# A change to a kernel

A Trainium2 kernel in Tile. Each change is traced through the code before it is run; then its result is given, and at the end why.

## The inputs

From the reference program:

~~~python
D_MODEL = 2048
BATCH = 1
SEQ = 256
DEPTH = 1
FOX_HEADS = 8
FOX_HEAD_DIM = 128
FOX_WIDTH = FOX_HEADS * FOX_HEAD_DIM
NSA_HEADS = 8
NSA_KV_GROUPS = 2
NSA_HPG = NSA_HEADS // NSA_KV_GROUPS
NSA_QK_DIM = 192
NSA_V_DIM = 128
NSA_WIDTH = NSA_HEADS * NSA_V_DIM
CMP_BLOCK = 32
CMP_STRIDE = 16
CMP_HIDDEN = 256
SEL_BLOCK = 64
SEL_TOPK = 16
SEL_LOCAL = 2
FORCE_SCORE = 1.0e4
WINDOW = 512
Q_BLOCK = 128
SEL_Q_CHUNK = 32
KV_K = NSA_KV_GROUPS * NSA_QK_DIM
KV_V = NSA_KV_GROUPS * NSA_V_DIM
D_FF = -(-(8 * D_MODEL) // (3 * 256)) * 256
RMS_EPS = 1e-6
IN_SPLITS = (FOX_WIDTH, FOX_WIDTH, FOX_WIDTH, FOX_HEADS,
             NSA_HEADS * NSA_QK_DIM, KV_K, KV_V, KV_K, KV_V, KV_K, KV_V,
             3 * NSA_HEADS, D_MODEL, D_MODEL)
D_IN = sum(IN_SPLITS)
kernel_name = "hybrid_fox_nsa_gated_parallel_block"
_drawn_inputs = setup_inputs
def setup_inputs(seed: int = 0) -> dict:
    key = jax.random.key(seed)
    ks = jax.random.split(key, 24)
    f32 = jnp.float32
    L = DEPTH
    def nrm(k, shape, fan_in):
        return jax.random.normal(k, shape, f32) * fan_in ** -0.5
    def gain(k, shape):
        return 1.0 + 0.02 * jax.random.normal(k, shape, f32)
    return {
        "x": jax.random.normal(ks[0], (BATCH, SEQ, D_MODEL), f32),
        "norm_attn": gain(ks[1], (L, D_MODEL)),
        "w_in": nrm(ks[2], (L, D_MODEL, D_IN), D_MODEL),
        "fox_f_bias": 3.0 + 0.1 * jax.random.normal(ks[3], (L, FOX_HEADS), f32),
        "fox_q_gain": gain(ks[4], (L, FOX_HEAD_DIM)),
        "fox_k_gain": gain(ks[5], (L, FOX_HEAD_DIM)),
        "nsa_q_gain": gain(ks[6], (L, NSA_QK_DIM)),
        "nsa_kc_gain": gain(ks[7], (L, NSA_QK_DIM)),
        "nsa_ks_gain": gain(ks[8], (L, NSA_QK_DIM)),
        "nsa_kw_gain": gain(ks[9], (L, NSA_QK_DIM)),
        "cmp_pe_k": 0.02 * jax.random.normal(ks[10], (L, CMP_BLOCK, NSA_QK_DIM), f32),
        "cmp_w1_k": nrm(ks[11], (L, CMP_BLOCK * NSA_QK_DIM, CMP_HIDDEN), CMP_BLOCK * NSA_QK_DIM),
        "cmp_w2_k": nrm(ks[12], (L, CMP_HIDDEN, NSA_QK_DIM), CMP_HIDDEN),
        "cmp_pe_v": 0.02 * jax.random.normal(ks[13], (L, CMP_BLOCK, NSA_V_DIM), f32),
        "cmp_w1_v": nrm(ks[14], (L, CMP_BLOCK * NSA_V_DIM, CMP_HIDDEN), CMP_BLOCK * NSA_V_DIM),
        "cmp_w2_v": nrm(ks[15], (L, CMP_HIDDEN, NSA_V_DIM), CMP_HIDDEN),
        "w_up_fox": nrm(ks[16], (L, FOX_WIDTH, D_MODEL), FOX_WIDTH),
        "w_up_nsa": nrm(ks[17], (L, NSA_WIDTH, D_MODEL), NSA_WIDTH),
        "w_out": nrm(ks[18], (L, D_MODEL, D_MODEL), D_MODEL),
        "norm_ffn": gain(ks[19], (L, D_MODEL)),
        "w_ffn_gate": nrm(ks[20], (L, D_MODEL, D_FF), D_MODEL),
        "w_ffn_up": nrm(ks[21], (L, D_MODEL, D_FF), D_MODEL),
        "w_ffn_down": nrm(ks[22], (L, D_FF, D_MODEL), D_FF),
    }
def setup_inputs(seed=0):
    import zlib
    import numpy as np
    out = dict(_drawn_inputs(seed))
    spreads = {}
    factors = {'norm_attn': 6.419,
     'fox_f_bias': 4.567,
     'fox_q_gain': 8.0,
     'fox_k_gain': 8.0,
     'nsa_q_gain': 8.0,
     'nsa_kc_gain': 8.0,
     'nsa_ks_gain': 8.0,
     'nsa_kw_gain': 8.0,
     'cmp_pe_k': 8.0,
     'cmp_pe_v': 43.274,
     'norm_ffn': 4.047}
    for name, (base, spread) in spreads.items():
        noise = np.random.default_rng([zlib.crc32(name.encode()), seed]).standard_normal(out[name].shape)
        drawn = base * np.exp(spread * noise) if base else spread * noise
        out[name] = __import__('jax').numpy.asarray(drawn.astype(out[name].dtype))
    for name, factor in factors.items():
        out[name] = (out[name] * factor).astype(out[name].dtype)
    return out
~~~

## The kernel

This version passes the check below. Parts that the changes do not touch are left out, as marked.

~~~python
from contextlib import ExitStack
import concourse.bass as bass
import concourse.tile as tile
from concourse import mybir
from concourse.masks import make_identity
from concourse._compat import with_exitstack
F32 = mybir.dt.float32
F32R = mybir.dt.float32r
AF = mybir.ActivationFunctionType
ALU = mybir.AluOpType
AX = mybir.AxisListType
P = 128
D = 2048
KB = D // P
T = 256
NT = T // P
# ... lines 17 to 19 left out
FH, FD = 8, 128
NH, DK, DV = 8, 192, 128
# ... lines 22 to 25 left out
RAW_BUFS, SPLIT_BUFS = 5, 4
LOAD_AHEAD, SPLIT_AHEAD = 8, 3
class Chunk:
    def __init__(self, src, nkb, n, mm, pre=None, done=None, need=None):
        self.src, self.nkb, self.n, self.mm = src, nkb, n, mm
        self.pre, self.done, self.need = pre, done, need
        self.raw = self.hi = self.lo = None
class Task:
    def __init__(self, gen):
        self.gen, self.wait, self.over = gen, 0, False
    def step(self):
        try:
            self.wait = next(self.gen) or 1
# ... lines 39 to 41 left out
def hybrid_block(ctx: ExitStack, tc: tile.TileContext, x, norm_attn, w_in, fox_f_bias,
# ... lines 43 to 46 left out
    (x, norm_attn, w_in, fox_f_bias, fox_q_gain, fox_k_gain, nsa_q_gain, nsa_kc_gain,
     nsa_ks_gain, nsa_kw_gain, cmp_pe_k, cmp_w1_k, cmp_w2_k, cmp_pe_v, cmp_w1_v, cmp_w2_v,
     w_up_fox, w_up_nsa, w_out, norm_ffn, w_ffn_gate, w_ffn_up, w_ffn_down, out) = (
        a[0] for a in (
            x, norm_attn, w_in, fox_f_bias, fox_q_gain, fox_k_gain, nsa_q_gain, nsa_kc_gain,
# ... lines 52 to 61 stand in the diff
    uid = [0]
# ... lines 63 to 76 stand in the diff
    vec = work.tile([46, P], F32, tag="pt", name="vec", bufs=2)
    nc.vector.memset(vec, 0.0)
    pek = work.tile([16, 384], F32, tag="p3", name="pek", bufs=2)
    pev = work.tile([32, P], F32, tag="p3", name="pev", bufs=2)
    fbias = const.tile([P, FH], F32, name="fbias")
    def load_vectors():
# ... lines 83 to 86 left out
        for j, g in enumerate((nsa_q_gain, nsa_kc_gain, nsa_ks_gain, nsa_kw_gain)):
            nc.sync.dma_start(vec[34 + j:35 + j, :], row(g[0:P]))
            for o in (0, DK - P):
                nc.sync.dma_start(vec[38 + j:39 + j, o:o + DK - P], row(g[P:DK]))
        nc.sync.dma_start(pek, cmp_pe_k.rearrange("(j i) d -> j (i d)", i=2))
        nc.sync.dma_start(pev, cmp_pe_v)
# ... lines 93 to 99 stand in the diff
    def spawn(gen):
        tk = Task(gen)
        tasks.append(tk)
        return tk
# ... lines 104 to 108 left out
    def slot():
        left = 2
        for tk in list(tasks):
            if tk.over:
                continue
            tk.wait -= 1
            if tk.wait <= 0 and left:
                tk.step()
                left -= 1
        tasks[:] = [tk for tk in tasks if not tk.over]
    def load(ch):
        ch.raw = wpool.tile([P, 1024], F32, tag="raw", name=nm("raw"), bufs=RAW_BUFS)
        eng = nc.scalar if ch is stream[0] else nc.sync
# ... lines 122 to 128 stand in the diff
        hi = wpool.tile([P, 1024], F32R, tag="hi", name=nm("hi"), bufs=SPLIT_BUFS)
        lo = wpool.tile([P, 1024], F32R, tag="lo", name=nm("lo"), bufs=SPLIT_BUFS)
        nc.scalar.activation(hi[:, :m], ch.raw[:, :m], AF.Copy)
        nc.vector.tensor_tensor(lo[:, :m], ch.raw[:, :m], hi[:, :m].bitcast(F32), op=ALU.subtract)
        ch.hi = hi[:, :m].rearrange("p (k n) -> p k n", k=ch.nkb)
        ch.lo = lo[:, :m].rearrange("p (k n) -> p k n", k=ch.nkb)
    def gemm(src, c0, n, nkb, stat, done, need=None, sizes=None):
        accs = []
        res = []
        kb1 = 0
        for w in sizes or [2] * (nkb // 2):
            kb0, kb1 = kb1, kb1 + w
            first, last = kb0 == 0, kb1 == nkb
            def pre(first=first):
                if first:
                    accs.extend(bank("acc") for _ in range(NT))
            def mm(ch, kb0=kb0, w=w, first=first, last=last):
                def one(t, j):
                    kb = kb0 + j
                    h, l = stat(kb, t, 0), stat(kb, t, 1)
                    o = accs[t][:, :n]
                    nc.tensor.matmul(o, h, ch.hi[:, j], start=first and j == 0, stop=False)
                    nc.tensor.matmul(o, h, ch.lo[:, j], start=False, stop=False)
                    nc.tensor.matmul(o, l, ch.hi[:, j], start=False, stop=last and j == w - 1)
                if last:
                    for t in range(NT):
                        for j in range(w):
                            one(t, j)
                else:
                    for j in range(w):
                        for t in range(NT):
                            one(t, j)
            fin = (lambda: done(accs)) if last else None
# ... lines 162 to 178 stand in the diff
            d = base[:, o:o + n]
            nc.gpsimd.iota(d, pattern=[[st_, n]], base=b, channel_multiplier=-1,
                           allow_small_or_imprecise_dtypes=True)
# ... lines 182 to 194 left out
    tp = bank("tp")
    for _ in range(12):
        nc.tensor.transpose(tp[:, 0:P], ident, ident)
    tp = bank("tp")
    nc.tensor.transpose(tp[:, 0:16], vna, ident[:16, :16])
    nc.vector.tensor_copy(vecT[:, 0:16], tp[:, 0:16])
    def vectors():
        tp = bank("tp")
# ... lines 203 to 207 left out
    def stat_of(tiles):
        return lambda kb, t, part: tiles[kb // 4][:, part, kb % 4, t * P:(t + 1) * P]
    def transpose_gain(dst, srcs, q, gcol):
        for k in range(4):
            b = bank("tp")[:, :T]
            c = q * 512 + k * P
            for t in range(NT):
                nc.tensor.transpose(b[:, t * P:(t + 1) * P], srcs[t][:, c:c + P], ident)
            g = vecT[:, gcol + q * 4 + k:gcol + q * 4 + k + 1]
            nc.scalar.activation(dst[:, 0, k], b, AF.Copy, scale=g)
            nc.vector.scalar_tensor_tensor(dst[:, 1, k], b, g, dst[:, 0, k].bitcast(F32),
                                           op0=ALU.mult, op1=ALU.subtract)
    def transpose_plain(dst, srcs):
        for t in range(NT):
            b = bank("tp")
            for j in range(4):
                nc.tensor.transpose(b[:, j * P:(j + 1) * P], srcs[t][:, j * P:(j + 1) * P], ident)
            b3 = b.rearrange("p (k c) -> p k c", k=4)
            hi = dst[:, 0, :, t * P:(t + 1) * P]
            nc.scalar.activation(hi, b3, AF.Copy)
            nc.vector.tensor_tensor(dst[:, 1, :, t * P:(t + 1) * P], b3, hi.bitcast(F32), op=ALU.subtract)
# ... lines 229 to 243 stand in the diff
                if t:
                    row_ssq(ss[:, 4 + q:5 + q], xs)
                else:
                    junk = wk([P, 512], "qs", 4)
                    nc.vector.tensor_tensor_reduce(out=junk, in0=xs, in1=xs, scale=1.0, scalar=0.0, op0=ALU.mult,
# ... lines 249 to 255 stand in the diff
        vectors()
        yield 3
        constants()
    spawn(x_norm())
# ... lines 260 to 276 stand in the diff
            nc.vector.tensor_scalar(cf[:, sl], r[:, sl], rx[:, t:t + 1], float(scale), op0=ALU.mult, op1=ALU.mult)
            q = wk([P, 512], "qs", 4)
            src = accs[t][:, c0:c0 + nh * dk].rearrange("p (h d) -> p h d", h=nh)
            q3 = q.rearrange("p (h d) -> p h d", d=P if dk == P else 2 * P)[:, :nh]
            nc.vector.tensor_tensor(q3[:, :, 0:dk], src, cf[:, sl].unsqueeze(2).to_broadcast([P, nh, dk]), op=ALU.mult)
# ... lines 282 to 288 left out
    def fox_qk(accs, dst, h0, scale, gcol):
        qs = yield from head_norm(accs, 0, 4, FD, scale)
# ... lines 291 to 308 left out
        nc.scalar.activation(da, a, AF.Copy, scale=vecT[:, VNA:VNA + 1])
        nc.scalar.activation(db, b, AF.Copy, scale=g)
# ... lines 311 to 314 left out
        ah, al, bh, bl = (k[:, groups, c:c + n] for k in (kah, kal, kbh, kbl[0:64]))
        nc.scalar.activation(ah, a, AF.Copy, scale=ga_)
        nc.scalar.activation(bh, b, AF.Copy, scale=gb_)
        nc.vector.scalar_tensor_tensor(al, a, ga_, ah.bitcast(F32), op0=ALU.mult, op1=ALU.subtract)
        nc.vector.scalar_tensor_tensor(bl, b[0:64], gb_[0:64], bh[0:64].bitcast(F32),
                                       op0=ALU.mult, op1=ALU.subtract)
    def nsa_qk(accs, c0, nh, scale, store):
        qs = yield from head_norm(accs, c0, nh, DK, scale)
# ... lines 323 to 339 left out
    vsw = const.tile([P, NT, 2, 2, DV], F32, name="vsw")
    vhl = const.tile([P, 2, 2, 2, DV], F32R, name="vhl")
    def v_split(j):
# ... lines 343 to 349 stand in the diff
            ext = tok[:, t, 640:896].rearrange("p (g d) -> p g d", g=2)
            put("v", ext[:, :, 0:64], g3[:, :, P:DK], t)
            put("v", ext[:, :, 64:P], g3[:, :, 0:64], t)
        st["xa", 0] = spawn(build_xa_k())
    def kv2(accs):
        tok = st["tok"]
# ... lines 356 to 375 left out
        nc.scalar.activation(e, e, AF.Exp, scale=-1.0)
# ... lines 377 to 387 left out
    def tok_transpose(y):
        tok, tT = st["tok"], st["tT"]
        b = bank("tp")
        for g in range(2):
            for t in range(NT):
                c = (g * DK, 640 + g * P, g * DK + 64, 384 + g * P)[y]
                nc.tensor.transpose(b[:, (g * 2 + t) * P:(g * 2 + t + 1) * P], tok[:, t, c:c + P], ident)
# ... lines 395 to 401 stand in the diff
        xa = st["xa_t"]
        for a in range(2):
            raw = wk([P, 8, 3, 30], "p3", 2)
            for g in range(2):
                for y, lo, hi, par in ((0, 0, P, 0), (1, 0, 64, 0), (1, 64, P, 1), (2, 0, P, 1)):
                    src = tT[lo:hi, y, g].rearrange("p (n j i) -> p j n i", j=8, i=2)[:, :, a:a + 15, par]
                    pe = vecT[lo:hi, VPK + 16 * y + 8 * a:VPK + 16 * y + 8 * a + 8]
# ... lines 409 to 415 stand in the diff
            xa[a] = xt
            yield 1
    def build_xa_v():
        yield 1
# ... lines 420 to 426 stand in the diff
                src = tT[:, 3, g].rearrange("p (n i) -> p i n", i=16)[:, :, a:a + 15]
                pe = vecT[:, VPV + 16 * a:VPV + 16 * a + 16]
                nc.vector.tensor_tensor(raw[:, :, g * 15:(g + 1) * 15], src,
                                        pe.unsqueeze(2).to_broadcast([P, 16, 15]), op=ALU.add)
            sl = slice(16 * a, 16 * a + 16)
# ... lines 432 to 436 left out
    def cmp_chunks():
        res = []
        for which, w1, nkb in ((0, cmp_w1_k, 48), (1, cmp_w1_v, 32)):
            for kb0 in range(0, nkb, 4):
                def mm(ch, which=which, kb0=kb0):
                    xt = st["xa_t"][2] if which else st["xa_t"][kb0 // 24]
# ... lines 443 to 451 left out
                last = kb0 + 4 == nkb
                fin = (lambda which=which: st.__setitem__(("cmp", which), spawn(cmp_finish(which)))) if last else None
# ... lines 454 to 461 left out
    def cmp_finish(which):
# ... lines 463 to 466 left out
        hs = wk([P, 2, 60], "qs", 4)
        nc.scalar.activation(hs.rearrange("p c n -> p (c n)"), b[:, 0:120], AF.Copy)
        pre = wk([P, 2, 30], "cs", 4)
        nc.vector.tensor_tensor(pre, hs[:, :, 0:30], hs[:, :, 30:60], op=ALU.add)
        e = wk([P, 2, 30], "cs", 4)
        nc.scalar.activation(e, pre, AF.Exp, scale=-1.0)
# ... lines 473 to 475 left out
        hid = wk([P, 2, 30], "cs", 4)
        nc.vector.tensor_tensor(hid, pre, rc, op=ALU.mult)
        w2 = cmp_w2_v if which else cmp_w2_k
        nd = DV if which else DK
# ... lines 480 to 482 left out
        if which:
# ... lines 484 to 489 left out
            nc.scalar.activation(vcg[:NCB, 0], b3, AF.Copy)
            nc.vector.tensor_tensor(vcg[:NCB, 1], b3, vcg[:NCB, 0].bitcast(F32), op=ALU.subtract)
            return
# ... lines 493 to 499 stand in the diff
        nc.scalar.activation(junk[:30, :DK], kn[:30, :DK], AF.Square, accum_out=ss[:30, 0:1])
        nc.vector.tensor_scalar(ss[:30, 1:2], ss[:30, 0:1], 1.0 / DK, EPS, op0=ALU.mult, op1=ALU.add)
        nc.gpsimd.tensor_tensor(ss[:30, 2:3], ss[:30, 1:2], nhalf[:30, 0:1], op=ALU.pow)
        nc.vector.tensor_scalar(kn[:30, :DK], kn[:30, :DK], ss[:30, 2:3], None, op0=ALU.mult)
# ... lines 504 to 510 left out
    def fox_decay(srcs):
# ... lines 512 to 517 left out
        nc.scalar.activation(u, az, AF.Exp, scale=-1.0)
# ... lines 519 to 524 left out
        s2 = wk([P, NT, FH], "fd", 8)
        nc.vector.tensor_tensor(s2, s, s, op=ALU.mult)
# ... lines 527 to 544 left out
        nct = wk([FH, T], "qs", 4)
        nc.vector.tensor_scalar(nct, b[:FH, 0:T], -1.0, None, op0=ALU.mult)
        nc.vector.tensor_copy(cq.rearrange("p t h -> p (t h)"), b[:, 256:272])
        yield 1
# ... lines 549 to 555 stand in the diff
        mx = wk([P, 6], "mx", 4)
        sm = wk([P, 6], "mx", 4)
        for j, (s, b, o) in enumerate(parts):
            nc.vector.tensor_tensor_reduce(out=o, in0=s, in1=b, scale=-1.0, scalar=3.0e38, op0=ALU.add,
# ... lines 560 to 564 left out
        if coef is not None:
            nc.vector.tensor_tensor(rc[:, :n], rc[:, :n], coef, op=ALU.mult)
        for j, (s, b, o) in enumerate(parts):
            nc.vector.tensor_scalar(o, o, rc[:, j:j + 1], None, op0=ALU.mult)
    def put_oT(dst, h, o):
        nc.scalar.activation(dst[0][:, h], o[:, :T], AF.Copy)
# ... lines 571 to 577 stand in the diff
            if h >= 0:
                o = bank("O")
                nc.tensor.matmul(o[:, 0:T], v[:, 0, h * FD:(h + 1) * FD], pt[h][:, 0:T], start=True, stop=False)
                nc.tensor.matmul(o[:, P:T], v[:, 1, h * FD:(h + 1) * FD], pt[h][:, T:384], start=False, stop=True)
                put_oT(oT, h, o)
# ... lines 583 to 590 left out
            if h < FH:
# ... lines 592 to 598 left out
                nc.tensor.matmul(sc[:, P:384], qT[:, h, P:T], kT[:, h, 0:T], start=True, stop=True)
                pb[h] = wk([P, 768], "p3", 2)
                softmax_parts([(sc[:, P:384], bf[:, P:384], pb[h][:, P:384]),
                               (sc[:, 0:P], bf[:, 0:P], pb[h][:, 0:P])], None)
# ... lines 603 to 609 stand in the diff
            nc.scalar.activation(q[:, 0], qa[:, h], AF.Copy)
            nc.vector.tensor_tensor(q[:, 1], qa[:, h], q[:, 0].bitcast(F32), op=ALU.subtract)
        q_split(0)
        yield 1
        for s in range(NH + 2):
# ... lines 615 to 677 left out
                               (sc[0][:, 256:271], bf[:, 527:542], p[:, 784:799])], gsw[:, h])
            yield 1 if s else 3
# ... lines 680 to 700 stand in the diff
                accs, c0, 2, DK ** -0.5, lambda t, a, b: put_q(h0, a, b, t))))
        return done
    sx = stat_of(xT)
    def proj(c0, n, done, **kw):
        return gemm(w_in, c0, n, KB, sx, done, **kw)
    stream = []
    stream += proj(OFF_KC, 512, kv1, sizes=[1, 1] + [2] * 7) + proj(OFF_KC + 512, 512, kv2)
    mid = []
# ... lines 709 to 716 left out
    def start_fox(fv_done):
        def done(accs):
            fv_done(accs)
            for tk in st["qk"] + [st["decay"]]:
                finish(tk)
            st["fox"] = spawn(fox_attention())
# ... lines 723 to 726 left out
    for i, ch in enumerate(mid):
        while cmps and i > first + (len(mid) - 1 - first) * (20 - len(cmps)) / 20:
            stream.append(cmps.pop(0))
        stream.append(ch)
    assert not cmps
    stream += tail
    ga = []
# ... lines 734 to 742 stand in the diff
            if i == 3:
                for t in range(NT):
                    nc.scalar.activation(ga[t], ga[t], AF.Sigmoid)
        return done
    for i in range(4):
        stream += proj(OFF_GA + 512 * i, 512, ga_evac(i))
    def up_a_evac(i):
        def done(accs):
            sl = slice(i * 512, (i + 1) * 512)
            for t in range(NT):
                nc.vector.tensor_tensor(ga[t][:, sl], accs[t], ga[t][:, sl], op=ALU.mult)
# ... lines 754 to 758 left out
    mT = [None] * 4
    mtask = {}
    def gb_evac(i):
        def done(accs):
            st["gb"] = []
            for t in range(NT):
                g = wk([P, 512], "qs", 4)
                nc.scalar.activation(g, accs[t], AF.Sigmoid, scale=rx[:, t:t + 1])
                st["gb"].append(g)
# ... lines 768 to 774 stand in the diff
            ms = []
            for t in range(NT):
                m = st["gb"][t]
                nc.vector.tensor_tensor(m, accs[t], m, op=ALU.mult)
                nc.vector.tensor_tensor(m, m, ga[t][:, i * 512:(i + 1) * 512], op=ALU.add)
                ms.append(m)
            mtask[i] = spawn(merge(i, st["gb"], ms))
        return done
    for i in range(4):
# ... lines 784 to 813 stand in the diff
        return done
# ... lines 815 to 870 stand in the diff
                    continue
                break
            if nload < 8 and nload % 2 == 0:
                load_x(nload // 2)
            load(stream[nload])
            nload += 1
            if nload == 9:
# ... lines 878 to 883 stand in the diff
        if ch.pre:
            ch.pre()
        ch.mm(ch)
        if i in (0, 2, 4):
# ... lines 888 to 893 stand in the diff
    while tasks:
        slot()
_INS = ["x", "norm_attn", "w_in", "fox_f_bias", "fox_q_gain", "fox_k_gain", "nsa_q_gain", "nsa_kc_gain",
        "nsa_ks_gain", "nsa_kw_gain", "cmp_pe_k", "cmp_w1_k", "cmp_w2_k", "cmp_pe_v", "cmp_w1_v",
        "cmp_w2_v", "w_up_fox", "w_up_nsa", "w_out", "norm_ffn", "w_ffn_gate", "w_ffn_up", "w_ffn_down"]
_OUTS = [((1, 256, 2048), "float32")]
def kernel(**inputs):
# ... lines 901 to 907 left out
    for name in _INS:
        a = _np.ascontiguousarray(inputs[name])
        arrays[f"in_{name}_dram"] = a
        args.append(nc.dram_tensor(f"in_{name}_dram", a.shape, _mybir.dt.from_np(a.dtype), kind="ExternalInput").ap())
    for i, (shape, dtype) in enumerate(_OUTS):
        dt = _mybir.dt.from_np(_np.dtype(dtype))
        args.append(nc.dram_tensor(f"out_{i}_dram", shape, dt, kind="ExternalOutput").ap())
# ... lines 915 to 919 left out
~~~

## The check

Each version is built for the chip and then run in the instruction-level simulator with its race detector on. The run must end, and the outputs must be finite and agree with the reference within bounds. A version can fail by a data race, a semaphore race, a deadlock, NaN or inf, wrong values, a read of memory that it has not written, or a refusal by the build. The simulator fills memory that was never written with NaN and refuses most reads of bytes that still belong to an earlier tile. Tile gives a tile its slot at its first write; tiles of one tag take their slots in the order in which the code first writes them, while other ready work may be reordered; a deadlock over slots is found when the kernel is built.

## Change 1, to the kernel above

~~~diff
--- before.py
+++ after.py
@@ -52,10 +52,15 @@
             nsa_ks_gain, nsa_kw_gain, cmp_pe_k, cmp_w1_k, cmp_w2_k, cmp_pe_v, cmp_w1_v,
             cmp_w2_v, w_up_fox, w_up_nsa, w_out, norm_ffn, w_ffn_gate, w_ffn_up,
             w_ffn_down, out))
-    const = ctx.enter_context(tc.tile_pool(name="const", bufs=1))
-    wpool = ctx.enter_context(tc.tile_pool(name="wpool", bufs=1))
-    big = ctx.enter_context(tc.tile_pool(name="big", bufs=12))
-    work = ctx.enter_context(tc.tile_pool(name="work", bufs=1))
+    keep = ctx.enter_context(tc.tile_pool(name="keep", bufs=1))
+    left = ctx.enter_context(ExitStack())
+    right = ctx.enter_context(ExitStack())
+    ypool = right.enter_context(tc.tile_pool(name="ypool", bufs=4, side="right"))
+    wpool = right.enter_context(tc.tile_pool(name="wpool", bufs=1, side="right"))
+    const = left.enter_context(tc.tile_pool(name="const", bufs=1))
+    mpool = left.enter_context(tc.tile_pool(name="mpool", bufs=4))
+    xpool = left.enter_context(tc.tile_pool(name="xpool", bufs=4))
+    work = left.enter_context(tc.tile_pool(name="work", bufs=1))
     dram = ctx.enter_context(tc.tile_pool(name="dram", bufs=1, space=bass.MemoryType.DRAM))
     psum = ctx.enter_context(tc.tile_pool(name="psum", bufs=1, space=bass.MemoryType.PSUM))
     ctx.enter_context(tc.manual_schedule())
@@ -63,14 +68,15 @@
     def nm(s):
         uid[0] += 1
         return f"{s}_{uid[0]}"
-    def u8(shape, dt=F32):
-        return big.tile(shape, dt, tag="u8", name=nm("u8"), bufs=12)
+    def u8(pool, shape, dt=F32):
+        return pool.tile(shape, dt, tag="u8", name=nm("u8"), bufs=4)
     def wk(shape, tag, bufs, dt=F32):
-        return work.tile(shape, dt, tag=tag, name=nm(tag), bufs=bufs)
+        pool = keep if tag in ("qs", "sm") else work
+        return pool.tile(shape, dt, tag=tag, name=nm(tag), bufs=bufs)
     def bank(tag):
         tag = "acc" if tag == "acc" else "m"
         return psum.tile([P, 512], F32, tag=tag, name=nm(tag), bufs=4)
-    xin = [u8([P, D]) for _ in range(NT)]
+    xin = [u8(mpool, [P, D]) for _ in range(NT)]
     def load_x(q):
         for t in range(NT):
             nc.sync.dma_start(xin[t][:, q * 512:(q + 1) * 512], x[t * P:(t + 1) * P, q * 512:(q + 1) * 512])
@@ -93,7 +99,7 @@
         nc.sync.dma_start(fbias, fox_f_bias.partition_broadcast(P))
     vna = work.tile([16, P], F32, tag="pt", name="vna", bufs=2)
     nc.scalar.dma_start(vna, norm_attn.rearrange("(k p) -> k p", p=P))
-    ident = const.tile([P, P], F32, name="ident")
+    ident = keep.tile([P, P], F32, name="ident")
     make_identity(nc, ident)
     chunks = []
     tasks = []
@@ -122,7 +128,7 @@
         eng.dma_start(ch.raw[:, :ch.nkb * ch.n].rearrange("p (k n) -> p k n", k=ch.nkb),
                       ch.src.rearrange("(k p) n -> p k n", p=P))
         if ch is stream[0]:
-            warm = wk([P, 16], "sm", 12)
+            warm = wk([P, 16], "sm", 11)
             nc.scalar.activation(warm[:, 0:1], ident[:, 0:1], AF.Exp)
     def split(ch):
         m = ch.nkb * ch.n
@@ -162,17 +168,17 @@
             nd = (lambda kb0=kb0: need(kb0)) if need else None
             res.append(Chunk(src[kb0 * P:kb1 * P, c0:c0 + n], w, n, mm, pre, fin, nd))
         return res
-    vecT = const.tile([P, 46 + 48 + 32], F32, name="vecT")
+    vecT = keep.tile([P, 46 + 48 + 32], F32, name="vecT")
     VA, VF, VQ, VK, VNA, VNB, VPK, VPV = 0, 16, 32, 33, 34, 38, 46, 94
     base = const.tile([P, 542], F32, name="base")
     maskF = const.tile([P, 384], F32, name="maskF")
     cvalid = const.tile([P, NH], F32, name="cvalid")
     tri = const.tile([P, 256], F32, name="tri")
     slope = [2.0 ** -(h + 1) for h in range(NH)]
-    nhalf = const.tile([P, 16], F32, name="nhalf")
+    nhalf = keep.tile([P, 16], F32, name="nhalf")
     nc.gpsimd.memset(nhalf, -0.5)
-    rx = const.tile([P, NT], F32, name="rx")
-    rh = const.tile([P, NT], F32, name="rh")
+    rx = keep.tile([P, NT], F32, name="rx")
+    rh = keep.tile([P, NT], F32, name="rh")
     def constants():
         for o, n, b, st_ in ((0, P, 0, 1), (P, T, -P, 1), (384, P, 0, 1), (512, NCB, CBLK - 1, STRIDE),
                              (527, NCB, CBLK - 1 - P, STRIDE)):
@@ -229,15 +235,15 @@
             yield 1
     def rstd_from(dst, ssq, n):
         w = ssq.shape[-1]
-        v = wk([P, 16], "sm", 12)
+        v = wk([P, 16], "sm", 11)
         nc.vector.tensor_scalar(v[:, :w], ssq, 1.0 / n, EPS, op0=ALU.mult, op1=ALU.add)
         nc.gpsimd.tensor_tensor(dst, v[:, :w], nhalf[:, :w], op=ALU.pow)
     def row_ssq(dst, src):
         junk = wk([P, 512], "qs", 4)
         nc.scalar.activation(junk[:, :src.shape[-1]], src, AF.Square, accum_out=dst)
-    xT = [u8([P, 2, 4, T], F32R) for _ in range(4)]
+    xT = [u8(xpool, [P, 2, 4, T], F32R) for _ in range(4)]
     def x_norm():
-        ss = wk([P, 16], "sm", 12)
+        ss = wk([P, 16], "sm", 11)
         for q in range(4):
             for t in range(NT):
                 xs = xin[t][:, q * 512:(q + 1) * 512]
@@ -249,7 +255,7 @@
                                                    op1=ALU.add, accum_out=ss[:, q:q + 1])
             if q < 3:
                 yield 1 if q == 0 else 2
-        s2 = wk([P, 16], "sm", 12)
+        s2 = wk([P, 16], "sm", 11)
         nc.vector.tensor_reduce(s2[:, :NT], ss[:, :8].rearrange("p (t q) -> p t q", t=NT), axis=AX.X, op=ALU.add)
         rstd_from(rx, s2[:, :NT], D)
         yield 1
@@ -260,17 +266,17 @@
     st = {"xa_t": [None] * 3}
     def head_norm(accs, c0, nh, dk, scale):
         n = NT * nh
-        ss = wk([P, 16], "sm", 12)
+        ss = wk([P, 16], "sm", 11)
         for t in range(NT):
             for j in range(nh):
                 junk = wk([P, 512], "qs", 4)
                 nc.scalar.activation(junk[:, :dk], accs[t][:, c0 + j * dk:c0 + (j + 1) * dk], AF.Square,
                                      scale=rx[:, t:t + 1], accum_out=ss[:, t * nh + j:t * nh + j + 1])
         yield 1
-        r = wk([P, 16], "sm", 12)
+        r = wk([P, 16], "sm", 11)
         rstd_from(r[:, :n], ss[:, :n], dk)
         yield 1
-        cf = wk([P, 16], "sm", 12)
+        cf = wk([P, 16], "sm", 11)
         qs = []
         for t in range(NT):
             sl = slice(t * nh, (t + 1) * nh)
@@ -343,7 +349,7 @@
         nc.scalar.activation(vhl[:, 0, j], vsw[:, 0, j], AF.Copy)
         nc.vector.tensor_tensor(vhl[:, 1, j], vsw[:, 0, j], vhl[:, 0, j].bitcast(F32), op=ALU.subtract)
     def kv1(accs):
-        tok = st["tok"] = u8([P, NT, 1024])
+        tok = st["tok"] = u8(mpool, [P, NT, 1024])
         for t in range(NT):
             put("a", tok[:, t, 0:512], accs[t], t)
             g3 = accs[t][:, 0:384].rearrange("p (g d) -> p g d", g=2)
@@ -395,7 +401,7 @@
         nc.vector.tensor_copy(tT[:, y].rearrange("p g t -> p (g t)"), b)
     def build_xa_k():
         yield 1
-        tT = st["tT"] = u8([P, 4, 2, T])
+        tT = st["tT"] = u8(mpool, [P, 4, 2, T])
         for y in range(3):
             tok_transpose(y)
             yield 1
@@ -409,7 +415,7 @@
                     nc.vector.tensor_tensor(raw[lo:hi, :, y, g * 15:(g + 1) * 15], src,
                                             pe.unsqueeze(2).to_broadcast([hi - lo, 8, 15]), op=ALU.add)
             yield 1
-            xt = u8([P, 24, 60], F32R)
+            xt = u8(ypool, [P, 24, 60], F32R)
             r2 = raw.rearrange("p j y n -> p (j y) n")
             nc.scalar.activation(xt[:, :, 0:30], r2, AF.Copy)
             nc.vector.tensor_tensor(xt[:, :, 30:60], r2, xt[:, :, 0:30].bitcast(F32), op=ALU.subtract)
@@ -420,7 +426,7 @@
         tT = st["tT"]
         tok_transpose(3)
         yield 1
-        xt = u8([P, 32, 60], F32R)
+        xt = u8(ypool, [P, 32, 60], F32R)
         for a in range(2):
             raw = wk([P, 16, 30], "p3", 2)
             for g in range(2):
@@ -493,7 +499,7 @@
         b = bank("tp")
         for c in range(2):
             nc.tensor.matmul(b[:30, :DK], hid[:, c], wt[:, c], start=c == 0, stop=c == 1)
-        ss = wk([P, 16], "sm", 12)
+        ss = wk([P, 16], "sm", 11)
         kn = wk([P, 512], "qs", 4)
         nc.vector.tensor_copy(kn[:30, :DK], b[:30, :DK])
         junk = wk([P, 512], "qs", 4)
@@ -549,7 +555,7 @@
         cd = dram.tile([FH, T], F32, name="cd")
         nc.gpsimd.dma_start(cd, nct)
         yield 2
-        st["cbc"] = u8([P, FH, T])
+        st["cbc"] = u8(mpool, [P, FH, T])
         nc.gpsimd.dma_start(st["cbc"], cd.partition_broadcast(P))
     def softmax_parts(parts, coef):
         n = len(parts)
@@ -571,7 +577,7 @@
         nc.vector.tensor_tensor(dst[1][:, h], o[:, :T], dst[0][:, h].bitcast(F32), op=ALU.subtract)
     def fox_attention():
         qT, kT, v, cbc = st["fqT"], st["fkT"], st["fv"], st["cbc"]
-        oT = st["oTf"] = [u8([P, FH, T], F32R) for _ in range(2)]
+        oT = st["oTf"] = [u8(ypool, [P, FH, T], F32R) for _ in range(2)]
         pb, pt = {}, {}
         for s in range(FH + 2):
             h = s - 2
@@ -603,7 +609,7 @@
             yield 3
     def nsa_attention():
         qa, qb = st["nqa"], st["nqb"]
-        oT = st["oTn"] = [u8([P, NH, T], F32R) for _ in range(2)]
+        oT = st["oTn"] = [u8(mpool, [P, NH, T], F32R) for _ in range(2)]
         pb, pt, qsp = {}, {}, {}
         def q_split(h):
             q = qsp[h] = wk([P, 2, T], "qs", 4, F32R)
@@ -680,21 +686,21 @@
     def fox_evac(key, gcol, h0, scale):
         def done(accs):
             if key not in st:
-                st[key] = u8([P, FH, T])
+                st[key] = u8(mpool, [P, FH, T])
             st.setdefault("qk", []).append(spawn(fox_qk(accs, st[key], h0, scale, gcol)))
         return done
     def fv_evac(c0):
         def done(accs):
             if "fv" not in st:
-                st["fv"] = u8([P, NT, 1024])
+                st["fv"] = u8(mpool, [P, NT, 1024])
             for t in range(NT):
                 put("av"[t], st["fv"][:, t, c0:c0 + 512], accs[t], t)
         return done
     def nq_evac(h0, c0):
         def done(accs):
             if "nqa" not in st:
-                st["nqa"] = u8([P, NH, T])
-                st["nqb"] = u8([P, NH, T], F32R)
+                st["nqa"] = u8(ypool, [P, NH, T])
+                st["nqb"] = u8(ypool, [P, NH, T], F32R)
             if c0:
                 st["decay"] = spawn(fox_decay([accs[t][:, 0:8] for t in range(NT)]))
             st.setdefault("nq", []).append(spawn(nsa_qk(
@@ -734,9 +740,9 @@
     def ga_evac(i):
         def done(accs):
             if i == 0:
-                ga.extend(u8([P, D]) for _ in range(NT))
                 for tk in st["nq"] + [st["gate"], st["cmp", 0], st["cmp", 1], st["fox"]]:
                     finish(tk)
+                ga.extend(u8(mpool, [P, D]) for _ in range(NT))
                 st["nsa"] = spawn(nsa_attention())
             for t in range(NT):
                 put("av"[t], ga[t][:, i * 512:(i + 1) * 512], accs[t], t)
@@ -768,7 +774,7 @@
         return done
     def merge(i, gb, ms):
         yield 1
-        mT[i] = u8([P, 2, 4, T], F32R)
+        mT[i] = u8(ypool, [P, 2, 4, T], F32R)
         yield from transpose_plain(mT[i], ms)
     def up_b_evac(i):
         def done(accs):
@@ -784,30 +790,83 @@
         stream += proj(OFF_GB + 512 * i, 512, gb_evac(i))
         stream += gemm(w_up_nsa, i * 512, 512, 8, stat_o("oTn"), up_b_evac(i),
                        need=lambda kb0: [st["nsa"]])
-    hs = []
-    hT = [None] * 4
+    pools = {}
+    n_att = len(stream)
+    def open2():
+        left.close()
+        pools[2] = left.enter_context(tc.tile_pool(name="pool2", bufs=1, reuse_waits="tile"))
+    def open3():
+        right.close()
+        pools[3] = right.enter_context(tc.tile_pool(name="pool3", bufs=1, side="right", reuse_waits="tile"))
+    def p2(shape, tag, bufs, dt=F32):
+        return pools[2].tile(shape, dt, tag=tag, name=nm(tag), bufs=bufs)
+    def p3(shape, tag, bufs, dt=F32):
+        return pools[3].tile(shape, dt, tag=tag, name=nm(tag), bufs=bufs)
+    hacc = dram.tile([T, D], F32, name="hacc")
+    hss = keep.tile([P, NT, 4], F32, name="hss")
+    SH = (0, 2, 4)
+    def put_plain(dst, b, gains):
+        for k in range(2):
+            hi, lo, src = dst[:, 0, k], dst[:, 1, k], b[:, k * T:(k + 1) * T]
+            if gains is None:
+                continue
+            nc.scalar.activation(hi, src, AF.Copy, scale=gains[k])
+            nc.vector.scalar_tensor_tensor(lo, src, gains[k], hi.bitcast(F32), op0=ALU.mult, op1=ALU.subtract)
+        if gains is None:
+            d0, d1 = (dst[:, o].rearrange("p k t -> p (k t)") for o in range(2))
+            nc.scalar.activation(d0, b, AF.Copy)
+            nc.vector.tensor_tensor(d1, b, d0.bitcast(F32), op=ALU.subtract)
+    def put_seven(dst, b, gains):
+        f = p2([P, 8, P], "F", 1)
+        f2 = f.rearrange("p o t -> p (o t)")
+        if gains is None:
+            nc.scalar.activation(f2[:, 0:512], b, AF.Copy)
+        else:
+            for k in range(2):
+                nc.scalar.activation(f2[:, k * T:(k + 1) * T], b[:, k * T:(k + 1) * T], AF.Copy, scale=gains[k])
+        nc.vector.tensor_tensor(f[:, 4], f[:, 3], f[:, 0], op=ALU.subtract)
+        nc.vector.tensor_tensor(f[:, 5], f[:, 1], f[:, 0], op=ALU.subtract)
+        nc.vector.scalar_tensor_tensor(f[:, 6], f[:, 4], -1.0, f[:, 1], op0=ALU.mult, op1=ALU.subtract)
+        nc.vector.tensor_tensor(f[:, 7], f[:, 2], f[:, 6], op=ALU.add)
+        d0, d1 = (dst[:, o].rearrange("p o t -> p (o t)") for o in range(2))
+        src = f2[:, (8 - dst.shape[2]) * P:8 * P]
+        nc.scalar.activation(d0, src, AF.Copy)
+        nc.vector.tensor_tensor(d1, src, d0.bitcast(F32), op=ALU.subtract)
+    def transpose_pair(make, srcs, c, seven, gains=None):
+        b = bank("tp")
+        for k in range(2):
+            for o, t in enumerate((1, 0) if seven and k == 0 else (0, 1)):
+                nc.tensor.transpose(b[:, (2 * k + o) * P:(2 * k + o + 1) * P],
+                                    srcs[t][:, c + k * P:c + (k + 1) * P], ident)
+        dst = make(seven)
+        (put_seven if seven else put_plain)(dst, b, gains)
+        return dst
+    hT = [None] * 8
     htask = {}
-    hss = const.tile([P, NT, 4], F32, name="hss")
     xre = {}
+    def make_h(seven):
+        return p2([P, 2, 8, P], "h7", len(SH), F32R) if seven else p2([P, 2, 2, T], "hp", 8 - len(SH), F32R)
     def load_xre(i):
-        xre[i] = [wk([P, 512], "qs", 4) for _ in range(NT)]
+        xre[i] = [p2([P, 512], "q2", 5) for _ in range(NT)]
         for t in range(NT):
             nc.gpsimd.dma_start(xre[i][t], x[t * P:(t + 1) * P, i * 512:(i + 1) * 512])
     def h_tail(i):
         yield 1
-        hT[i] = u8([P, 2, 4, T], F32R)
-        transpose_gain(hT[i], hs, i, VF)
+        for a in range(2):
+            kp = 2 * i + a
+            gains = [vecT[:, VF + 2 * kp + k:VF + 2 * kp + k + 1] for k in range(2)]
+            hT[kp] = transpose_pair(make_h, xre[i], a * 256, kp in SH, gains)
+            yield 1
     def out_evac(i):
         def done(accs):
-            if i == 0:
-                hs.extend(u8([P, D]) for _ in range(NT))
-            sl = slice(i * 512, (i + 1) * 512)
             load_xre(i)
             for t in range(NT):
-                nc.vector.tensor_tensor(hs[t][:, sl], accs[t], xre[i][t], op=ALU.add)
-                row_ssq(hss[:, t, i:i + 1], hs[t][:, sl])
+                h = xre[i][t]
+                nc.vector.tensor_tensor(h, accs[t], h, op=ALU.add)
+                row_ssq(hss[:, t, i:i + 1], h)
+                nc.sync.dma_start(hacc[t * P:(t + 1) * P, i * 512:(i + 1) * 512], h)
             if i == 3:
-                s2 = wk([P, 16], "sm", 12)
+                s2 = wk([P, 16], "sm", 11)
                 nc.vector.tensor_reduce(s2[:, :NT], hss, axis=AX.X, op=ALU.add)
                 rstd_from(rh, s2[:, :NT], D)
             htask[i] = spawn(h_tail(i))
@@ -815,56 +874,199 @@
     for i in range(4):
         stream += gemm(w_out, i * 512, 512, KB, stat_of(mT), out_evac(i),
                        need=lambda kb0: [mtask[kb0 // 4]])
-    hid = [None] * 11
-    ftask = {}
-    def gate_evac(f):
-        def done(accs):
-            st["fg"] = []
+    PARTS = 4
+    class Pair:
+        def __init__(self, unit, kp, seven, srcs, mm, pre=None, mid=None, done=None, need=None):
+            self.unit, self.kp, self.seven, self.srcs, self.mm = unit, kp, seven, srcs, mm
+            self.pre, self.mid, self.done, self.need = pre, mid, done, need
+            self.parts = 2 if seven else 1
+            self.raw = None
+            self.op = []
+        def load(self):
+            self.raw = p2([P, 4, 512], "raw8", 3)
+            for src, dst in zip(self.srcs, (self.raw[:, 1:3], self.raw[:, 0:4:3])):
+                nc.sync.dma_start(dst, src.rearrange("(k p) n -> p k n", p=P))
+        def split(self, n):
+            mk = (p2, p2, p3, p3)[n % PARTS]
+            hi, lo = (mk([P, 4, 512], k, 2, F32R) for k in ("hi8", "lo8"))
+            src, m = self.raw, 4
+            if self.seven:
+                if not self.op:
+                    w = self.raw
+                    s = self.sums = p3([P, 4, 512], "sums", 1)
+                    nc.vector.tensor_tensor(s[:, 0:2], w[:, 0].unsqueeze(1).to_broadcast([P, 2, 512]), w[:, 1:4:2],
+                                            op=ALU.add)
+                    nc.vector.tensor_tensor(s[:, 2], s[:, 0], w[:, 3], op=ALU.add)
+                    nc.vector.tensor_tensor(s[:, 3], s[:, 2], w[:, 2], op=ALU.add)
+                    src, m = w[:, 1:4], 3
+                else:
+                    src = self.sums
+            h, l = hi[:, :m], lo[:, :m]
+            nc.scalar.activation(h, src, AF.Copy)
+            nc.vector.tensor_tensor(l, src, h.bitcast(F32), op=ALU.subtract)
+            self.op.append((hi, lo))
+        def free(self):
+            self.raw = self.sums = None
+            self.op = []
+    def unit(order, sevens, srcs, act, done, need, hooks=None, add=None):
+        hooks = hooks or {}
+        ns = sum(kp in sevens for kp in order)
+        plain = {(0, 0): "m2", (0, 1): "m3", (1, 0): "m4", (1, 1): "c"} if ns else {
+            (t, c): ("c", t, c) for t in range(NT) for c in range(2)}
+        total, seen, bk = {}, {}, {}
+        for kp in order:
+            for k in [f"m{j}" for j in range(1, 8)] if kp in sevens else list(plain.values()) * 2:
+                total[k] = total.get(k, 0) + 1
+        def mac(key, h, l, hi, lo):
+            if key not in bk:
+                bk[key] = bank("acc" if key in ("m1", "m5", "m6", "m7") or isinstance(key, tuple) else "tp")
+            o, n = bk[key], seen.get(key, 0)
+            seen[key] = n + 1
+            nc.tensor.matmul(o, h, hi, start=n == 0, stop=False)
+            nc.tensor.matmul(o, h, lo, start=False, stop=False)
+            nc.tensor.matmul(o, l, hi, start=False, stop=n + 1 == total[key])
+        def mm_seven(ch):
+            a = act(ch.kp)
+            o0 = a.shape[2] - 7
+            for key, o, part, slot_ in (("m1", 0, 0, 0), ("m5", 3, 1, 0), ("m7", 4, 1, 1), ("m6", 5, 1, 2),
+                                        ("m2", 1, 0, 1), ("m4", 2, 1, 3), ("m3", 6, 0, 2)):
+                hi, lo = ch.op[part]
+                mac(key, a[:, 0, o0 + o], a[:, 1, o0 + o], hi[:, slot_], lo[:, slot_])
+        def mm_plain(ch):
+            a = act(ch.kp)
+            hi, lo = ch.op[0]
+            for c in range(2):
+                if c and ch.mid:
+                    ch.mid()
+                for t in range(NT):
+                    for k in range(2):
+                        sl = ((1, 2), (0, 3))[c][k]
+                        if a.shape[2] == 8:
+                            ah, al = (a[:, o, ((1, 2), (0, 3))[t][k]] for o in range(2))
+                        else:
+                            ah, al = (a[:, o, k, t * P:(t + 1) * P] for o in range(2))
+                        mac(plain[t, c], ah, al, hi[:, sl], lo[:, sl])
+        sb = {}
+        def half(tag_pool, bufs):
+            return p2([P, 512], "q2", 5) if tag_pool == 2 else wk([P, 512], "qs", 4)
+        def combine():
+            t1, u, t3, w = half(1, 4), half(2, 6), half(1, 4), half(2, 6)
+            tt = nc.vector.tensor_tensor
+            nc.scalar.activation(t1, bk["m1"], AF.Copy)
+            tt(u, bk["m6"], t1, op=ALU.add)
+            tt(t3, bk["m7"], u, op=ALU.add)
+            tt(w, bk["m5"], t3, op=ALU.add)
+            tt(u, bk["m5"], u, op=ALU.add)
+            if add is not None:
+                d = add()
+                tt(t1, t1, d[0, 0], op=ALU.add)
+                tt(t3, t3, d[1, 0], op=ALU.add)
+                tt(u, u, d[0, 1], op=ALU.subtract)
+                tt(w, w, d[1, 1], op=ALU.subtract)
+            for k in ("m1", "m5", "m6", "m7"):
+                del bk[k]
+            sb.update({(0, 0): t1, (0, 1): u, (1, 0): t3, (1, 1): w})
+        def last():
+            if not ns:
+                done({k: bk[plain[k]] for k in plain}, True)
+            else:
+                for k in ((0, 0), (1, 0), (0, 1), (1, 1)):
+                    t = sb[k]
+                    nc.vector.tensor_tensor(t, bk[plain[k]], t, op=ALU.subtract if k[1] else ALU.add)
+                done(sb, False)
+            bk.clear()
+        last7 = max((j for j, kp in enumerate(order) if kp in sevens), default=-1)
+        for j, kp in enumerate(order):
+            def fin(j=j):
+                if j == last7:
+                    combine()
+                if j == len(order) - 1:
+                    last()
+            sv = kp in sevens
+            pre, mid = hooks.get((j, 0)), hooks.get((j, 1))
+            stream.append(Pair(unit, kp, sv, srcs(kp), mm_seven if sv else mm_plain, pre, mid, fin,
+                               (lambda kp=kp: need(kp)) if need else None))
+    hid = {}
+    hsrc = {}
+    GROUPS = ((0, 4), (4, 8), (8, 11))
+    SD = {8: (0, 2, 4), 6: (0, 2)}
+    def make_hid(seven):
+        return p3([P, 2, 7, P], "i7", 3, F32R) if seven else p3([P, 2, 2, T], "ip", 5, F32R)
+    def hid_pair(f, a, g):
+        f0, f1 = GROUPS[g]
+        hid[f, a] = transpose_pair(make_hid, hsrc[f], a * 256, (f - f0) * 2 + a in SD[2 * (f1 - f0)])
+    def swiglu(f):
+        def done(c, in_psum):
+            g = {}
             for t in range(NT):
-                g = wk([P, 512], "qs", 4)
-                nc.scalar.activation(g, accs[t], AF.Silu, scale=rh[:, t:t + 1])
-                st["fg"].append(g)
+                g[t] = wk([P, 512], "qs", 4) if in_psum else c[t, 0]
+                nc.scalar.activation(g[t], c[t, 0], AF.Silu, scale=rh[:, t:t + 1])
+            hsrc[f] = []
+            for t in range(NT):
+                o = p2([P, 512], "q2", 5) if in_psum else c[t, 1]
+                nc.vector.scalar_tensor_tensor(o, c[t, 1], rh[:, t:t + 1], g[t], op0=ALU.mult, op1=ALU.mult)
+                hsrc[f].append(o)
         return done
-    def hid_tail(f, gs):
-        yield 1
-        hid[f] = u8([P, 2, 4, T], F32R)
-        yield from transpose_plain(hid[f], gs)
-    def up_evac(f):
-        def done(accs):
-            gs = st["fg"]
+    def two(w, r0, c0):
+        return lambda kp: [w[r0 + kp * 2 * P:r0 + (kp + 1) * 2 * P, c:c + 512] for c in (c0, c0 + 512)]
+    def down(g, i):
+        pre = {}
+        final = g == len(GROUPS) - 1
+        cols = lambda c: slice((2 * i + c) * 512, (2 * i + c + 1) * 512)
+        def fetch():
             for t in range(NT):
-                nc.vector.scalar_tensor_tensor(gs[t], accs[t], rh[:, t:t + 1], gs[t], op0=ALU.mult, op1=ALU.mult)
-            ftask[f] = spawn(hid_tail(f, gs))
-        return done
-    def down_evac(i, final):
-        def done(accs):
-            sl = slice(i * 512, (i + 1) * 512)
-            for t in range(NT):
-                nc.vector.tensor_tensor(hs[t][:, sl], accs[t], hs[t][:, sl], op=ALU.add)
+                for c in range(2):
+                    pre[t, c] = p2([P, 512], "q2", 5) if c else wk([P, 512], "qs", 4)
+                    nc.gpsimd.dma_start(pre[t, c], hacc[t * P:(t + 1) * P, cols(c)])
+        def done(c, in_psum):
+            for t, h in ((0, 0), (1, 0), (0, 1), (1, 1)):
+                rows = slice(t * P, (t + 1) * P)
                 if final:
-                    nc.sync.dma_start(out[t * P:(t + 1) * P, sl], hs[t][:, sl])
-        return done
-    sh = stat_of(hT)
-    for f0, f1 in ((0, 6), (6, 11)):
+                    nc.sync.dma_start(out[rows, cols(h)], c[t, h])
+                else:
+                    nc.gpsimd.dma_start(hacc[rows, cols(h)], c[t, h], accum_op=ALU.add)
+        return fetch, done, (lambda: pre) if final else None
+    pend = []
+    for g, (f0, f1) in enumerate(GROUPS):
         for f in range(f0, f1):
-            nd = lambda kb0: [htask[kb0 // 4]]
-            stream += gemm(w_ffn_gate, f * 512, 512, KB, sh, gate_evac(f), need=nd)
-            stream += gemm(w_ffn_up, f * 512, 512, KB, sh, up_evac(f), need=nd)
-        for i in range(4):
-            stream += gemm(w_ffn_down[f0 * 512:f1 * 512, :], i * 512, 512, (f1 - f0) * 4,
-                           lambda kb, t, part, f0=f0: hid[f0 + kb // 4][:, part, kb % 4, t * P:(t + 1) * P],
-                           down_evac(i, f1 == 11), need=lambda kb0, f0=f0: [ftask[f0 + kb0 // 4]])
+            sevens = SH if f else ()
+            order = [0, 2, 1, 3, 4, 5, 6, 7] if f else list(range(8))
+            hooks = {}
+            if pend:
+                q = pend.pop()
+                hooks = {(2, 0): lambda q=q: hid_pair(q, 0, g_of[q]), (2, 1): lambda q=q: hid_pair(q, 1, g_of[q])}
+            unit(order, sevens, lambda kp, f=f: [w[kp * 2 * P:(kp + 1) * 2 * P, f * 512:(f + 1) * 512]
+                                                 for w in (w_ffn_gate, w_ffn_up)],
+                 lambda kp: hT[kp], swiglu(f), lambda kp: [htask[kp // 2]], hooks)
+            pend.append(f)
+        n = 2 * (f1 - f0)
+        order = [0, 2, 1] + list(range(3, n))
+        for i in range(2):
+            fetch, done, add = down(g, i)
+            hooks = {}
+            if pend:
+                q = pend.pop()
+                hooks = {(2, 0): lambda q=q: hid_pair(q, 0, g_of[q]), (2, 1): lambda q=q: hid_pair(q, 1, g_of[q])}
+            if add:
+                hooks[0, 0] = fetch
+            unit(order, SD[n], two(w_ffn_down, f0 * 512, i * 1024),
+                 lambda kp, f0=f0: hid[f0 + kp // 2, kp % 2], done, None, hooks, add)
+    g_of = {f: g for g, (f0, f1) in enumerate(GROUPS) for f in range(f0, f1)}
     nload = nsplit = 0
+    ffn = next(j for j, ch in enumerate(stream) if isinstance(ch, Pair))
     def split_ahead(i):
-        return min(i + min(SPLIT_AHEAD, 2 + i // 4), len(stream) - 1)
+        return min(i + min(SPLIT_AHEAD, 2 + i // 4), ffn - 1)
     def split_next():
         nonlocal nsplit
         split(stream[nsplit])
         nsplit += 1
         if nsplit == 1:
             transpose_gain(xT[0], xin, 0, VA)
-    for i, ch in enumerate(stream):
-        while nload < min(i + LOAD_AHEAD, len(stream)):
+    def run_att(i, ch):
+        nonlocal nload
+        if i == n_att:
+            open2()
+        while nload < min(i + LOAD_AHEAD, ffn):
             if nload - nsplit >= RAW_BUFS:
                 if nsplit <= split_ahead(i):
                     split_next()
@@ -878,6 +1080,35 @@
                 load_vectors()
         while nsplit <= split_ahead(i):
             split_next()
+    parts = [(j, o) for j in range(ffn, len(stream)) for o in range(stream[j].parts)]
+    npart = 0
+    pload = ffn
+    def run_ffn(i):
+        nonlocal npart, pload
+        if i == ffn:
+            open3()
+        while True:
+            moved = False
+            split_upto = parts[npart - 1][0] if npart else ffn - 1
+            raw_out = pload - 1 - split_upto
+            if pload < len(stream) and raw_out < 3 and (i >= ffn or i + 8 >= ffn):
+                stream[pload].load()
+                pload += 1
+                moved = True
+            elif npart < len(parts):
+                j, o = parts[npart]
+                out_parts = sum(1 for (q, _) in parts[:npart] if q >= i)
+                if j < pload and out_parts < (PARTS if i >= ffn else 2) and (i >= ffn or i + 3 >= ffn):
+                    stream[j].split(npart)
+                    npart += 1
+                    moved = True
+            if not moved:
+                break
+    for i, ch in enumerate(stream):
+        if i < ffn:
+            run_att(i, ch)
+        if i + 8 >= ffn:
+            run_ffn(i)
         if ch.need:
             for tk in ch.need():
                 finish(tk)
@@ -888,6 +1119,11 @@
             transpose_gain(xT[i // 2 + 1], xin, i // 2 + 1, VA)
         if ch.done:
             ch.done()
+        if i >= ffn:
+            ch.free()
+            slot()
+            slot()
+            continue
         ch.raw = ch.hi = ch.lo = None
         if ch.nkb < 4:
             slot()
~~~

### Trace

**1. Inventory, in diff order.**
- Pools: `big` (12 slots of `u8`) is split into `mpool`, `xpool` and `ypool`, 4 slots each. `const` and `work` move to a closable left stack, `wpool` and `ypool` to a right stack. Tags `qs` and `sm`, `ident`, `vecT`, `nhalf`, `rx` and `rh` go to `keep`.
- `sm` goes from 12 to 11 buffers. Every `u8` call names its pool.
- `ga_evac`: the `finish` loop moves before `ga.extend`.
- `open2`/`open3` close the stacks and open `pool2`/`pool3`. New DRAM tile `hacc`, with `hss` in `keep`.
- `transpose_pair`, `put_plain`, `put_seven`, `h_tail`, `out_evac`: h lives in `q2` tiles (5 buffers) and in `hacc`, and `hT` becomes 8 pairs.
- `Pair`, `unit`, `swiglu`, `down`: the FFN becomes a seven-product scheme over tags `raw8`, `hi8`, `lo8`, `sums`, `q2`, `qs` and PSUM tags `acc` and `m` (4 banks each).
- Driver: `run_att` and `run_ffn`.

**2. Is the seven-product algebra right?** The transposes give f0=A21, f1=A11, f2=A12, f3=A22. Then f4=A22-A21, f5=A11-A21, f6=A21-A22-A11, f7=A12+f6. `load` gives raw1=B11, raw2=B21, raw0=B12, raw3=B22. The sums are s0=B11+B12, s1=B12+B22, s2=B11+B12+B22=Σ, s3=Σ+B21.
- C11 = m1+m2 = A11B11+A12B21.
- u = m1+m6+m5 = A21B22-A22B22-A11(B12+B22). m3-u = A12B22+A11B12, which is C12.
- t3 = m7+m1+m6 = A21B11-A22Σ. With m4=A22(Σ+B21), C21 is right.
- w = m5+t3 = -A21B12-A22B22, and "c"-w is C22.

The residual enters with `tt(u, u, d[0, 1], op=ALU.subtract)` and is subtracted again in `last`, so its sign is right.

**3. Do the index offsets agree?** `make_h` keeps 8 blocks, so `o0 = 1`, while `make_hid` keeps 7 and `src` starts at block 1, so `o0 = 0`. Both put m1 on A11. The plain use of an 8-block pair takes (1,2) and (0,3), which are A11, A12 and A21, A22. Correct.

**4. Start and stop flags.** A seven adds one to each of m1..m7, and a plain pair adds two to m2, m3, m4 and c. `mac` starts at n=0 and stops at n+1==total. Each key has its own bank, so no other group's clear touches it; the PSUM page's warning about two groups sharing a bank does not arise.

**5. PSUM banks.** In a unit with sevens, m1, m5, m7, m6 fill `acc`, and m2, m4, m3 take three `m` banks. At j=2, `hid_pair(q, 0)` takes the fourth `m` bank. `hid_pair(q, 1)` needs that one back, and so does "c". That is enough only if the evacuation of the first transpose runs. Its last reader is a VectorE operation: `nc.vector.tensor_tensor(d1, b, d0.bitcast(F32), op=ALU.subtract)` in `put_plain`. Kept for step 8.

**6. `hi8`/`lo8`, `raw8` and `sums`.** Parts rotate over p2, p2, p3, p3 with 2 buffers each, and `out_parts < PARTS` keeps at most four unconsumed. Before the FFN the limit is 2, so only p2 is used, and unit f=0 has no sevens, so `sums` in `pool3` is not touched before `open3`. `raw_out < 3` matches the 3 buffers of `raw8`. These close.

**7. `q2` through the ordinary units: do 5 slots do?** In `out_evac`, each i takes two, held until `h_tail(i)`; two generations make 4. For f=0, `swiglu` allocates 2. For f=1, the order is 0,2,1,3,4,..., so `last7` is j=4. `hid_pair(0, …)` at j=2 has already read the two held tiles when `combine` takes u and w. The peak is 4. Groups 0 and 1 of `down` have n=8 and sevens (0,2,4), again `last7`=4, with no prefetch. They close.

**8. `q2` in the final group, i=0.** f=10 ends with `done(sb, False)`, so `o = c[t, 1]` makes `hsrc[10]` the tiles u and w: 2 slots of `q2`. Then `pend` is [10], and `down(2, 0)` sets hooks (2,0) and (2,1) for `hid_pair(10, …)` and `hooks[0, 0] = fetch`.
- j=0: `fetch` takes `p2([P, 512], "q2", 5) if c`, for t=0 and t=1: 4 slots held.
- n=6, `SD[6]` is (0,2), and the order is [0,2,1,3,4,5], so `last7` is j=1, not 4.
- End of j=1: `combine()` writes u into the fifth slot. `tt(w, bk["m5"], t3, op=ALU.add)` needs a sixth.

The call says `half(2, 6)`, but `half` ignores its second argument and asks for 5 buffers.

**9. Can any of the five be released before w?** u is in use. `pre[0,1]` and `pre[1,1]` are read only by the `tt(u, u, d[0, 1], …)` and `tt(w, w, d[1, 1], …)` lines, after w in VectorE's order, the second of them itself needing w. The remaining two are `hsrc[10]`. Both are read by the transposes of `hid_pair(10, 0)` and of `hid_pair(10, 1)`, issued at j=2.

The first four transposes can run on TensorE, taking the fourth `m` bank. The second set needs an `m` bank; m2, m4 and m3 still accumulate, so only the first transpose's bank can come free. Pair (10,0) has index 4, not in (0,2), so `put_plain` evacuates it, ending with a VectorE subtract issued after w. In code order that subtract stays behind w. The cycle is: w waits for `hsrc[10]`, which waits for the second transposes, which wait for the bank, which waits for VectorE behind w.

Could the schedule place the subtract ahead of w? The kernel enters `tc.manual_schedule()`, whose exact freedom is not printed. Only such a move would break the cycle.

**10. `qs` there.** Two prefetch tiles plus t1 and t3 make 4 of 4, so this tag just fits.

**11. `hacc` ordering.** The stores, the accumulating DMAs from GpSimd and the final fetch all go through one DRAM tile. The DMA page warns that an accumulate must wait for earlier accesses to the same bytes; Tile tracks accesses per tile and emits those waits. No race follows.

**12. Attention pools.** `ga` (2) with `oTn` (2) fills `mpool` after `finish(st["fox"])` has issued the last readers of the fox tiles. `mT` takes four `ypool` slots after the `oTf` and `nq` readers are issued. The moved `finish` suits this. Part of the order is left out. The full space total cannot be formed.

**13. Weighing.** The arithmetic, flags and DRAM order hold. The one fault is the sixth `q2` tile in the last group's first unit: five slots, with the release behind the blocked VectorE operation. In code order it is certain and would be found at build as a slot deadlock. The residual doubt is whether the scheduler may lift the `put_plain` subtract over w. The forecast is a deadlock.

Verdict before the run: it deadlocks (chance of passing: 16 in 100).

### Result

The version deadlocked.

~~~text
DeadlockException: Deadlock detected!
Tile qs_2130_11592 (needed by I-11593, InstDMACopy from kernel.py::1020) is waiting for a slot of tag 'qs' of pool 'keep' (bufs=4); all of that tag's slots are held by qs_2086_11343, qs_2088_11347, qs_2103_11414, qs_2105_11416.
Tile q2_2106_11417 (needed by I-11421, InstTensorTensor from kernel.py::958) is waiting for a slot of tag 'q2' of pool 'pool2' (bufs=5); all of that tag's slots are held by q2_2068_11218, q2_2070_11220, q2_2087_11345, q2_2089_11349, q2_2104_11415.
Tile m_2115_11461 (needed by I-11462, InstMatmult from kernel.py::839) is waiting for a slot of tag 'm' of pool 'psum' (bufs=4); all of that tag's slots are held by m_2094_11367, m_2095_11371, m_2096_11375, m_2113_11441.
Tile raw8_2109_11431 (needed by I-11432, InstDMACopy from kernel.py::888) is waiting for a slot of tag 'raw8' of pool 'pool2' (bufs=3); all of that tag's slots are held by raw8_2083_11304, raw8_2099_11383, raw8_2102_11390.
If the tiles on a line above must be live at the same time, raise bufs= for their tag or give some of them another tag.
  line 1151, in kernel: with _tile.TileContext(nc) as tc:
~~~

## Trying a fix

Steps 8 and 9 found it: `q2_2106_11417` is w, the sixth tile for five slots. Four were held by `hsrc[10]` and the prefetch, `q2_2104_11415` is u. The second transpose's bank, `m_2115_11461`, waits behind w. Both `hid_pair` calls must precede `combine`.

~~~diff
--- before.py
+++ after.py
@@ -1050,4 +1050,7 @@
             if add:
                 hooks[0, 0] = fetch
+                if (2, 0) in hooks:
+                    early = [hooks.pop((2, 0)), hooks.pop((2, 1))]
+                    hooks[1, 0] = lambda early=early: [go() for go in early]
             unit(order, SD[n], two(w_ffn_down, f0 * 512, i * 1024),
                  lambda kp, f0=f0: hid[f0 + kp // 2, kp % 2], done, None, hooks, add)
~~~

At j=1 the first transpose takes the fourth `m` bank and its evacuation precedes `combine`, so the second can reuse it. Both `hsrc[10]` tiles are then read, and u and w bring `q2` to four of five. `c` takes its bank only at j=2. In the second final unit two prefetches plus u and w also make four. No byte is added. The remaining risk is a value or ordering fault that the build failure hid. Chance of passing: 82 in 100.

The patched version passed the check.

The run confirms that the version builds and passes, though the patched version was not run on a chip. The patch cures the fault: `hsrc[10]` is read before `combine`. It gives up the second transpose's place between the halves of a plain pair. "Both `hid_pair` calls must precede `combine`" is too strong: a sixth slot for w would also open the cycle. Groups of n=8 need no mending: `last7` is 4, with no prefetch.

## Why change 1 failed

The rule comes from the message and the code: a tile waits for its first write while all `bufs` slots of its tag are held, so there is a deadlock when the release of every one of those slots waits for that write, directly or through other waits. Here the last readers of `hsrc[10]` are TensorE transposes, which reach w through the bank and the VectorE subtract. Before the change there was no `q2` tag and no `combine`. `up_evac` passed `gs` to the spawned `hid_tail`, whose evacuations stood behind no write that needed the slots of `gs`.

On a chip. The build stops while the instructions are being ordered, so no program exists and nothing reaches a chip.

The trace in hindsight. The forecast of a deadlock was right. Steps 8 and 9 decided it, and both hold. Step 5 is too broad in naming a VectorE operation as the bank's last reader: where the first pair is a seven, `put_seven` reads the bank with ScalarE alone. It holds for a plain pair such as (10, 0), which is the one that step 9 uses. The result settles step 9's open doubt: the schedule did not escape the cycle by moving the `put_plain` subtract. It also bears out step 10: two prefetch tiles, t1 and t3 fill the four `qs` slots. Step 12 leaned on left-out lines and on a space total that could not be formed; the patched version leaves both as they were and passes.

To carry over. When one unit of a repeated schedule differs from the others, as here by fewer blocks and a prefetch, recount each tag's live tiles at each first write. Where they would exceed the slots, check that the last readers of at least one held tile can finish without that write; if they cannot, move them ahead of it or give the tag another slot.
